# A change to a kernel

A Trainium2 kernel in Tile. Each change is traced through the code before it is run; then its result is given, and at the end why.

## The inputs

From the reference program:

~~~python
D_MODEL = 1024
BATCH = 1
SEQ = 512
DEPTH = 2
GRID_W = 64
CTX_LEN = 256
HEAD_DIM = 64
A_HEADS = 6
A_KV = 2
B_HEADS = 4
B_QK_DIM = HEAD_DIM // 2
C_HEADS = 6
C_KV = 2
MIX_WIDTH = (A_HEADS + B_HEADS + C_HEADS) * HEAD_DIM
IN_WIDTHS = (A_HEADS * HEAD_DIM, A_KV * HEAD_DIM, A_KV * HEAD_DIM,
             B_HEADS * HEAD_DIM, B_HEADS * HEAD_DIM, B_HEADS * HEAD_DIM,
             C_HEADS * HEAD_DIM, C_KV * HEAD_DIM, C_KV * HEAD_DIM)
IN_WIDTH = sum(IN_WIDTHS)
D_FF = -(-(8 * D_MODEL) // (3 * 256)) * 256
WINDOW = 128
Q_BLOCK = 128
ROPE_THETA = 10000.0
EPS = 1e-6
NEG_INF = -1e30
kernel_name = 'hybrid_parallel_heads_dit_block'
_drawn_inputs = setup_inputs
def setup_inputs(seed: int = 0) -> dict:
    key = jax.random.key(seed)
    ks = jax.random.split(key, 24)
    D = D_MODEL
    def nrm(k, shape, scale):
        return jax.random.normal(k, shape, jnp.float32) * scale
    return {
        'x': nrm(ks[0], (BATCH, SEQ, D), 1.0),
        'c': nrm(ks[1], (BATCH, D), 1.0),
        'ctx': nrm(ks[2], (BATCH, CTX_LEN, D), 1.0),
        'c_ctx': nrm(ks[3], (D,), 1.0),
        'w_ada': nrm(ks[4], (DEPTH, D, 6 * D), 0.5 * D ** -0.5),
        'b_ada': nrm(ks[5], (DEPTH, 6 * D), 0.02),
        'g_attn': 1.0 + nrm(ks[6], (DEPTH, D), 0.05),
        'g_ffn': 1.0 + nrm(ks[7], (DEPTH, D), 0.05),
        'w_in': nrm(ks[8], (DEPTH, D, IN_WIDTH), D ** -0.5),
        'g_q': 1.0 + nrm(ks[9], (DEPTH, HEAD_DIM), 0.05),
        'g_k': 1.0 + nrm(ks[10], (DEPTH, HEAD_DIM), 0.05),
        'lam_q1': nrm(ks[11], (DEPTH, B_QK_DIM), 0.1),
        'lam_k1': nrm(ks[12], (DEPTH, B_QK_DIM), 0.1),
        'lam_q2': nrm(ks[13], (DEPTH, B_QK_DIM), 0.1),
        'lam_k2': nrm(ks[14], (DEPTH, B_QK_DIM), 0.1),
        'g_subln': 1.0 + nrm(ks[15], (DEPTH, HEAD_DIM), 0.05),
        'sink_logit': nrm(ks[16], (DEPTH, C_HEADS), 0.5),
        'w_out': nrm(ks[17], (DEPTH, MIX_WIDTH, D), MIX_WIDTH ** -0.5),
        'w_ff1': nrm(ks[18], (DEPTH, D, D_FF), D ** -0.5),
        'w_ff3': nrm(ks[19], (DEPTH, D, D_FF), D ** -0.5),
        'w_ff2': nrm(ks[20], (DEPTH, D_FF, D), D_FF ** -0.5),
        'g_final': 1.0 + nrm(ks[21], (D,), 0.05),
    }
def setup_inputs(seed=0):
    import zlib
    import numpy as np
    out = dict(_drawn_inputs(seed))
    spreads = {}
    factors = {'g_attn': 7.139,
     'g_q': 8.0,
     'g_k': 8.0,
     'lam_q1': 5.791,
     'lam_k1': 8.0,
     'lam_q2': 8.0,
     'lam_k2': 8.0,
     'g_subln': 6.975,
     'sink_logit': 8.0}
    for name, (base, spread) in spreads.items():
        noise = np.random.default_rng([zlib.crc32(name.encode()), seed]).standard_normal(out[name].shape)
        drawn = base * np.exp(spread * noise) if base else spread * noise
        out[name] = jnp.asarray(drawn.astype(out[name].dtype))
    for name, factor in factors.items():
        out[name] = (out[name] * factor).astype(out[name].dtype)
    return out
~~~

## The kernel

This version passes the check below. Parts that the changes do not touch are left out, as marked.

~~~python
# ... lines 1 to 3 stand in the diff
import concourse.bass as bass
import concourse.tile as tile
from concourse import mybir
from concourse._compat import with_exitstack
F32 = mybir.dt.float32
F32R = mybir.dt.float32r
AF = mybir.ActivationFunctionType
ALU = mybir.AluOpType
AX = mybir.AxisListType
PSUM = bass.MemoryType.PSUM
DRAM = bass.MemoryType.DRAM
D = 1024
KT = 8
SEQ = 512
CTX = 256
NX = 4
NC = 2
DFF = 2816
FT = DFF // 128
EPS = 1e-6
MASKED = -1e30
# ... lines 25 to 30 stand in the diff
    tc: tile.TileContext,
    x, c, ctx_in, c_ctx, w_ada, b_ada, g_attn, g_ffn, w_in, g_q, g_k,
    lam_q1, lam_k1, lam_q2, lam_k2, g_subln, sink_logit, w_out, w_ff1, w_ff3, w_ff2, g_final,
    k_ident, k_mask, k_ones, k_ropeA, k_ropeB,
# ... lines 35 to 45 stand in the diff
    cnt = [0]
    def nm(s):
# ... lines 48 to 62 stand in the diff
        return cp.tile([128] + list(shape), dt, tag=name, name=name)
    prow = C([128], "prow")
    sp.dma_start(prow[0:8], c.rearrange("b (k p) -> (b k) p", p=128))
    sp.dma_start(prow[8:16], c_ctx.rearrange("(k p) -> k p", p=128))
    ident = C([128], "ident")
    sp.dma_start(ident, k_ident)
    sp.dma_start(prow[16:32], g_attn.rearrange("l (k p) -> (l k) p", p=128))
    sp.dma_start(prow[32:48], g_ffn.rearrange("l (k p) -> (l k) p", p=128))
    for h in range(2):
        sp.dma_start(prow[48:50, 64 * h:64 * h + 64], g_subln)
    brow = C([512], "brow")
    sp.dma_start(brow[0:24], b_ada.rearrange("l (j n) -> (l j) n", n=512))
    pcol = C([50], "pcol")
# ... lines 76 to 78 left out
    cstat = C([KT, 32], "cstat")
# ... lines 80 to 82 left out
    mhalf = C([8], "mhalf")
    pool.memset(mhalf, -0.5)
    gscr = dr.tile([2, 2, 2, 1024], F32, tag="gscr", name="gscr")
    def ada_block(l, blk):
        ps = [PT() for _ in range(4)]
        for kt in range(KT):
            ws = []
            for a in range(2):
                w = U([1024], name="wa")
                c0 = blk * 2048 + a * 1024
                sp.dma_start(w, w_ada[l, kt * 128:kt * 128 + 128, c0:c0 + 1024])
                ws.append(w)
            for g in range(4):
                pe.matmul(ps[g][32 * g:32 * g + 32, :], lhsT=cstat[:, kt, :],
                          rhs=ws[g // 2][:, (g % 2) * 512:(g % 2) * 512 + 512], start=(kt == 0), stop=False)
        for g in range(4):
            j = l * 12 + blk * 4 + g
            pe.matmul(ps[g][32 * g:32 * g + 32, :], lhsT=ident[0:24, j:j + 1].to_broadcast([24, 32]),
# ... lines 101 to 113 stand in the diff
        sc = C([2, 4, 2], "sc" + tag)
        sh = C([2, 4, 2], "sh" + tag)
        for a in range(2):
            dve.scalar_tensor_tensor(
                sc[:, a], qc[:, :, a, :], 1.0,
                gcol[:, 4 * a:4 * a + 4].rearrange("p (j o) -> p j o", o=1).to_broadcast([128, 4, 2]),
                op0=ALU.add, op1=ALU.mult)
            dve.tensor_copy(sh[:, a], qs[:, :, a, :])
        return sc.rearrange("p a j r -> p (a j) r"), sh.rearrange("p a j r -> p (a j) r")
    def gate_write(l, w, R, g0):
        for a in range(2):
            g = g0 + a
# ... lines 126 to 132 stand in the diff
        q = ada_cols(ada_block(l, 0))
        mods[l, 0] = norm_coefs(q[:, :, 0:2, :], q[:, :, 2:4, :], pcol[:, 16 + 8 * l:24 + 8 * l], f"a{l}")
    def ada_rest(l):
        R1 = ada_block(l, 1)
        q1 = ada_cols(R1)
        gate_write(l, 0, R1, 0)
        R2 = ada_block(l, 2)
# ... lines 140 to 142 left out
    def split_w(load, shape):
        st = U(shape, name="ws")
        load(st)
        hi = U(shape, F32R, name="wh")
        act.copy(hi, st)
        lo = U(shape, F32R, name="wl")
        dve.tensor_tensor(lo, st, f(hi), ALU.subtract)
        return hi, lo
    def row_rstd(xt, junk):
        ss = tiny(1)
        act.activation(junk, xt, AF.Square, accum_out=ss)
        ms = tiny(1)
        dve.tensor_scalar(ms, ss, 1.0 / D, EPS, op0=ALU.mult, op1=ALU.add)
        rs = tiny(1)
        pool.tensor_tensor(rs, ms, mhalf[:, 0:1], ALU.pow)
        return rs
    def new_hT():
        hx = [[U([2, 512], F32R, name="hx") for _ in range(2)] for _ in range(4)]
        hc = [[U([4, 256], F32R, name="hc") for _ in range(2)] for _ in range(2)]
        return hx, hc
    def norm_tile(xt, i, r, coef, hT):
# ... lines 164 to 166 left out
        rs = row_rstd(xt, xn)
        dve.tensor_scalar_mul(xn, xt, rs)
        t2 = U([8, 128], name="t2")
        for hf in range(2):
# ... lines 171 to 174 left out
            for j in range(4):
                kt = 4 * hf + j
                dve.tensor_scalar(t2[:, kt, :], t[:, 128 * j:128 * j + 128], sc[:, kt, r:r + 1], sh[:, kt, r:r + 1],
                                  op0=ALU.mult, op1=ALU.add)
# ... lines 179 to 181 left out
            parts = [(hc[a], t2[:, 4 * a:4 * a + 4, :]) for a in range(2)]
        for (hi, lo), src in parts:
            act.copy(hi[:, :, 128 * i:128 * i + 128], src)
            dve.tensor_tensor(lo[:, :, 128 * i:128 * i + 128], src, f(hi[:, :, 128 * i:128 * i + 128]), ALU.subtract)
    def h_stat(hT, r, i, kt, hl):
        hx, hc = hT
        if r == 0:
# ... lines 189 to 195 stand in the diff
        src = x[0] if r == 0 else ctx_in[0]
        sp.dma_start(t, src[128 * i:128 * i + 128, :])
        xt0[r, i] = t
    identR = C([128], "identR", F32R)
    act.copy(identR, ident)
    mst = U([384], name="mst")
    sp.dma_start(mst, k_mask)
    maskR = C([384], "maskR", F32R)
    act.copy(maskR, mst)
    ones = C([128], "ones")
    sp.dma_start(ones, k_ones)
    ropeA = C([NX, 2, 64], "ropeA")
    sp.dma_start(ropeA, k_ropeA)
    ropeB = C([NX, 2, 32], "ropeB")
    sp.dma_start(ropeB, k_ropeB)
    sinkb = C([2, 6], "sinkb")
    sp.dma_start(sinkb.rearrange("p l h -> p (l h)"), sink_logit.rearrange("(o l) h -> o (l h)", o=1).to_broadcast([128, 12]))
    nsink = C([2, 6], "nsink")
    dve.tensor_scalar_mul(nsink, sinkb, -1.0)
    gqk = C([2, 2, 64], "gqk")
    for a, src in enumerate((g_q, g_k)):
        sp.dma_start(gqk[:, :, a, :], src.rearrange("(o l) d -> o l d", o=1).to_broadcast([128, 2, 64]))
    dve.tensor_scalar_mul(gqk[:, :, 0, :], gqk[:, :, 0, :], SA)
    lamt = C([2, 2, 2, 32], "lamt")
    for a, (s1, s2) in enumerate(((lam_q1, lam_q2), (lam_k1, lam_k2))):
        for b, src in enumerate((s1, s2)):
            sp.dma_start(lamt[:, :, a, b, :], src.rearrange("(o l) d -> o l d", o=1).to_broadcast([128, 2, 32]))
    lamp = C([2, 2, 32], "lamp")
    dve.tensor_tensor(lamp, lamt[:, :, 0], lamt[:, :, 1], ALU.mult)
    lame = C([2, 2, 1], "lame")
    dve.tensor_reduce(lame, lamp, axis=AX.X, op=ALU.add)
    act.activation(lame, lame, AF.Exp)
    nlam = C([2], "nlam")
    gsub = C([2], "gsub")
    lam_init = [0.8 - 0.6 * math.exp(-0.3 * l) for l in range(2)]
    for l in range(2):
        dve.scalar_tensor_tensor(nlam[:, l:l + 1], lame[:, l, 1], -lam_init[l], lame[:, l, 0],
                                 op0=ALU.add, op1=ALU.subtract)
        dve.tensor_scalar_mul(gsub[:, l:l + 1], pcol[:, 48 + l:49 + l], 1.0 - lam_init[l])
    epsb = C([1], "epsb")
    dve.memset(epsb, EPS)
    xscr = dr.tile([NX, 128, 1024], F32, tag="xscr", name="xscr")
# ... lines 238 to 248 stand in the diff
                              ALU.mult)
        for a in range(2):
            for hf in range(2):
                gsl = gqk[:, l, a, :].rearrange("p (b h e) -> p b h e", b=2, h=2)
                for b in range(2):
                    dve.tensor_tensor(
                        ropeG[:, a, :, 1, :].rearrange("p t (b h e) -> p t b h e", b=2, h=2)[:, :, b, hf, :],
                        ropeA[:, :, 1, :].rearrange("p t (b h e) -> p t b h e", b=2, h=2)[:, :, b, hf, :],
                        gsl[:, b, 1 - hf:2 - hf, :].to_broadcast([128, NX, 16]),
                        ALU.mult)
        def proj_chunk(segs, use_tiles, evac):
            pieces = []
            for k2 in range(4):
                def load(st, k2=k2):
                    o = 0
                    for c0, n in segs:
                        sp.dma_start(st[:, :, o:o + n],
                                     w_in[l, 256 * k2:256 * k2 + 256, c0:c0 + n].rearrange("(k p) n -> p k n", p=128))
                        o += n
                pieces.append(split_w(load, [2, 512]))
            for r, i in use_tiles:
                t = PT()
                for kt in range(KT):
                    wh, wl = (p[:, kt % 2, :] for p in pieces[kt // 2])
                    for n, (hl, w) in enumerate(((0, wh), (0, wl), (1, wh))):
                        pe.matmul(t, lhsT=h_stat(hT, r, i, kt, hl), rhs=w,
                                  start=(kt == 0 and n == 0), stop=(kt == KT - 1 and n == 2))
                evac(r, i, t)
        Vx = [U([2, 4, 128], F32R, name="vx") for _ in range(4)]
        Vc = [U([4, 2, 128], F32R, name="vc") for _ in range(2)]
        def v_slot(h, kb):
            if kb < 4:
                return Vx[h // 2][:, h % 2, kb, :]
            return Vc[h // 4][:, h % 4, kb - 4, :]
        def evac_v(r, i, t):
            src = t.rearrange("p (h d) -> p h d", d=64)
            if r == 0:
                views = [(Vx[a][:, :, i, :], src[:, 2 * a:2 * a + 2, :]) for a in range(4)]
            else:
                views = [(Vc[a][:, :, i, :], src[:, 4 * a:4 * a + 4, :]) for a in range(2)]
# ... lines 289 to 294 stand in the diff
            key = (grp, r, i // 2)
            if key not in raws:
                raws[key] = U([2, 512], name="raw" + grp)
            return raws[key][:, i % 2, :]
        def rot(dst, src, tab, nh, hw, add_to=None):
            w = 4 * hw
            tb = tab.rearrange("p c (o w) -> p c o w", o=1)
            t1 = S2([nh * w], name="t1")
            dve.tensor_tensor(t1.rearrange("p (n w) -> p n w", w=w), src.rearrange("p (n w) -> p n w", w=w),
                              tb[:, 0].to_broadcast([128, nh, w]), ALU.mult)
            t2 = S2([nh * w], name="t2")
            s4 = src.rearrange("p (n b h e) -> p n b h e", b=2, h=2, e=hw)
            d4 = t2.rearrange("p (n b h e) -> p n b h e", b=2, h=2, e=hw)
            sn = tab[:, 1].rearrange("p (o b h e) -> p o b h e", o=1, b=2, h=2, e=hw)
            for hf in range(2):
                dve.tensor_tensor(d4[:, :, :, hf, :], s4[:, :, :, 1 - hf, :],
                                  sn[:, :, :, hf, :].to_broadcast([128, nh, 2, hw]), ALU.mult)
            pool.tensor_tensor(dst, t1, t2, ALU.add)
        def evac_a(r, i, t):
            dst = raw_tile("a", r, i)
# ... lines 315 to 317 left out
            dve.tensor_reduce(ss, sq.rearrange("p (h d) -> p h d", d=64), axis=AX.X, op=ALU.add)
            ms = tiny(8)
            dve.tensor_scalar(ms, ss, 1.0 / 64, EPS, op0=ALU.mult, op1=ALU.add)
            rs = tiny(8)
            pool.tensor_tensor(rs, ms, mhalf, ALU.pow)
            xn = S2([512], name="qn")
            dve.tensor_tensor(xn.rearrange("p (h d) -> p h d", d=64), t.rearrange("p (h d) -> p h d", d=64),
                              rs.rearrange("p (h o) -> p h o", o=1).to_broadcast([128, 8, 64]), ALU.mult)
            for a, (c0, nh) in enumerate(((0, 6), (384, 2))):
                if r == 0:
                    rot(dst[:, c0:c0 + 64 * nh], xn[:, c0:c0 + 64 * nh], ropeG[:, a, i], nh, 16)
                else:
                    dve.tensor_tensor(dst[:, c0:c0 + 64 * nh].rearrange("p (h d) -> p h d", d=64),
                                      xn[:, c0:c0 + 64 * nh].rearrange("p (h d) -> p h d", d=64),
                                      gqk[:, l, a:a + 1, :].to_broadcast([128, nh, 64]), ALU.mult)
        def evac_plain(grp, nq, scale, tab, nh, hw):
            def ev(r, i, t):
                dst = raw_tile(grp, r, i)
# ... lines 336 to 341 left out
        def stack_ac(grp):
# ... lines 343 to 346 left out
            for r, i in tiles:
                raw = raw_tile(grp, r, i).rearrange("p (h d) -> p h d", d=64)
                jobs = []
                if r == 0 or not last:
# ... lines 351 to 353 left out
                    for h in range(6):
                        dst = Qx[h // 2][:, h % 2] if r == 0 else Qc[h // 4][:, h % 4]
                        jobs.append((f(stq[:, h]).rearrange("p s d -> p (s d)"), dst))
                rk = raw[:, 6:8].rearrange("p h (o d) -> p h o d", o=1).to_broadcast([128, 2, 2, 64])
                stk = S2([2, 2, 2, 64], F32R, name="stk")
                act.copy(stk[:, :, 0], rk)
                dve.tensor_tensor(stk[:, :, 1], rk, f(stk[:, :, 0]), ALU.subtract)
                for g in range(2):
                    for hl in range(2):
                        dst = Kx[g][:, hl] if r == 0 else Kc[:, g, hl]
                        jobs.append((f(stk[:, g, hl]).rearrange("p o d -> p (o d)"), dst))
                run_transposes(jobs, i)
            return Qx, Qc, Kx, Kc
        def stack_b():
            Qx = [U([2, 512], F32R, name="bqx") for _ in range(4)]
            Kx = [U([2, 512], F32R, name="bkx") for _ in range(4)]
            Qc = [U([4, 256], F32R, name="bqc") for _ in range(2)] if not last else None
            Kc = [U([4, 256], F32R, name="bkc") for _ in range(2)]
            for r, i in tiles:
                raw = raw_tile("b", r, i).rearrange("p (m o d) -> p m o d", o=1, d=32)
                jobs = []
                if r == 0 or not last:
                    rq = raw[:, 0:8].to_broadcast([128, 8, 2, 32])
                    stq = U([8, 2, 2, 32], F32R, name="stbq")
                    act.copy(stq[:, :, :, 0, :], rq)
                    dve.tensor_tensor(stq[:, :, :, 1, :], rq, f(stq[:, :, :, 0, :]), ALU.subtract)
                    for m in range(8):
                        dst = Qx[m // 2][:, m % 2] if r == 0 else Qc[m // 4][:, m % 4]
                        jobs.append((f(stq[:, m]).rearrange("p o s d -> p (o s d)"), dst))
                rk = raw[:, 8:16].to_broadcast([128, 8, 2, 32])
                stk = U([8, 2, 2, 32], F32R, name="stbk")
                act.copy(stk[:, :, 0], rk)
                dve.tensor_tensor(stk[:, :, 1], rk, f(stk[:, :, 0]), ALU.subtract)
                for m in range(8):
                    dst = Kx[m // 2][:, m % 2] if r == 0 else Kc[m // 4][:, m % 4]
                    jobs.append((f(stk[:, m]).rearrange("p s o d -> p (s o d)"), dst))
                run_transposes(jobs, i)
            return Qx, Qc, Kx, Kc
        def run_transposes(jobs, i):
            for j0 in range(0, len(jobs), 4):
                t = PT()
                part = jobs[j0:j0 + 4]
# ... lines 396 to 402 stand in the diff
            if r == 0:
                if Ox[kt] is None:
                    Ox[kt] = U([2, 512], F32R, name="ox")
                dst = Ox[kt]
            else:
                if Oc[kt // 2] is None:
                    Oc[kt // 2] = U([2, 2, 256], F32R, name="oc")
                dst = Oc[kt // 2][:, kt % 2]
            act.copy(dst[:, 0, :], src)
            dve.tensor_tensor(dst[:, 1, :], src, f(dst[:, 0, :]), ALU.subtract)
        def softmax_rows(sview, P, sink=None):
            ng = tiny(1)
            dve.tensor_reduce(ng, sview, axis=AX.X, op=ALU.max, negate=True)
            if sink is not None:
# ... lines 417 to 420 left out
            act.activation(P, sview, AF.Exp, bias=ng, accum_out=rsum)
            if sink is not None:
                e = tiny(1)
                act.activation(e, ng, AF.Exp, bias=sinkb[:, l, sink:sink + 1])
                r2 = tiny(1)
                dve.tensor_tensor(r2, rsum, e, ALU.add)
                rsum = r2
            rr = tiny(1)
            dve.reciprocal(rr, rsum)
            return rr
        def pv(Ps, vslots, ncols):
            acc = PT()
            nk = len(vslots)
            for kb, vs in enumerate(vslots):
# ... lines 435 to 438 left out
                act.copy(pt[:, 0, :ncols], t[:, :ncols])
                dve.tensor_tensor(pt[:, 1, :ncols], t[:, :ncols], f(pt[:, 0, :ncols]), ALU.subtract)
                for hl in range(2):
# ... lines 442 to 444 left out
        def join(acc, o32, odd, av, ov):
            lo, hi = slice(0, 64), slice(64, 128)
# ... lines 447 to 451 left out
        def attn_a(stk):
            Qx, Qc, Kx, Kc = stk
            for hp in range(3):
                for r in range(1 if last else 2):
                    n = 512 if r == 0 else 256
                    o32 = S2([512], name="o32")
                    for h in (2 * hp, 2 * hp + 1):
# ... lines 459 to 473 left out
                        acc = pv(Ps, [v_slot(g, kb) for kb in range(0 if r == 0 else 4, 6)], n)
                        join(acc, o32, h % 2, lambda z: z[:, :n], lambda z: z[:, :n])
                    split_o(o32[:, :n], hp, r)
        def attn_b(stk):
            Qx, Qc, Kx, Kc = stk
            for hp in range(2):
                for r in range(1 if last else 2):
                    n = 512 if r == 0 else 256
                    o32 = S2([512], name="o32b")
                    for h in (2 * hp, 2 * hp + 1):
                        Ps = []
                        for i in range(n // 128):
                            k0 = 0 if r == 0 else 512
                            PP, RR = [], []
                            for mm in range(2):
                                m = 2 * h + mm
# ... lines 490 to 495 left out
                                RR.append(softmax_rows(s[:, k0:768], P[:, k0:768]))
                                PP.append(P)
                            nl = tiny(1)
                            dve.tensor_tensor(nl, RR[1], nlam[:, l:l + 1], ALU.mult)
                            dve.tensor_scalar_mul(PP[1][:, k0:768], PP[1][:, k0:768], nl)
                            dve.scalar_tensor_tensor(PP[0][:, k0:768], PP[0][:, k0:768], RR[0], PP[1][:, k0:768],
                                                     op0=ALU.mult, op1=ALU.add)
                            Ps.append((PP[0], k0))
                        acc = pv(Ps, [v_slot(2 + h, kb) for kb in range(0 if r == 0 else 4, 6)], n)
                        join(acc, o32, h % 2, lambda z: z[:, :n], lambda z: z[:, :n])
# ... lines 506 to 510 left out
                    act.activation(rt[:, :n], t[:, :n], AF.Sqrt, scale=1.0 / 64, bias=epsb)
                    rc = S2([512], name="rcb")
                    dve.reciprocal(rc[:, :n], rt[:, :n])
# ... lines 514 to 517 left out
        def attn_c(stk):
            Qx, Qc, Kx, Kc = stk
            o32 = [S2([512], name="o32c") for _ in range(3)]
            for g in range(2):
                for i in range(NX):
                    b0, b1 = max(0, i - 1), min(NX, i + 2)
                    nl = (b1 - b0) * 128
                    m0 = 0 if i > 0 else 128
                    Ps = []
# ... lines 527 to 536 stand in the diff
                        rr = softmax_rows(s[:, 256:512 + nl], P[:, 0:256 + nl], sink=h)
                        dve.tensor_scalar_mul(P[:, 0:256 + nl], P[:, 0:256 + nl], rr)
                        Ps.append((P, 0))
                    vs = [v_slot(6 + g, 4), v_slot(6 + g, 5)] + [v_slot(6 + g, b) for b in range(b0, b1)]
                    acc = pv(Ps, vs, 384)
                    for j in range(3):
                        h = 3 * g + j
                        join(acc, o32[h // 2], h % 2, lambda z: z[:, 128 * j:128 * j + 128] if z is acc else z[:, 0:128],
# ... lines 545 to 547 left out
            if last:
                return
            for hp in range(3):
                o32c = S2([512], name="o32cc")
                for h in (2 * hp, 2 * hp + 1):
                    g = h // 3
                    Ps = []
                    for i in range(NC):
                        s = PS()
                        q = Qc[h // 4][:, h % 4, 128 * i:128 * i + 128]
                        for hl in range(2):
                            pe.matmul(s[:, 0:256], lhsT=q, rhs=Kc[:, g, hl], start=(hl == 0), stop=(hl == 1))
                        P = U([256], name="Pcc")
                        rr = softmax_rows(s[:, 0:256], P, sink=h)
                        dve.tensor_scalar_mul(P, P, rr)
                        Ps.append((P, 0))
# ... lines 564 to 576 stand in the diff
        for r, i in qtiles:
            t = U([1024], name="xr")
            if r == 1:
                src = ctx_in[0, 128 * i:128 * i + 128, :]
            else:
                src = x[0, 128 * i:128 * i + 128, :] if l == 0 else xscr[i]
            sp.dma_start(t, src)
            xt[r, i] = t
        def add_gated(xv, ps, gv):
            tmp = S2([512], name="ag")
            dve.tensor_tensor(tmp, ps, gv, ALU.mult)
            dve.tensor_tensor(xv, xv, tmp, ALU.add)
        wo = []
        for kt in range(KT):
            def load(st, kt=kt):
                sp.dma_start(st, w_out[l, 128 * kt:128 * kt + 128, :])
            wo.append(split_w(load, [1024]))
        hT = None
        for r, i in qtiles:
            ps = [PT(), PT()]
            for kt in range(KT):
                for n, (ol, wl) in enumerate(((0, 0), (0, 1), (1, 0))):
                    st = (Ox[kt][:, ol, 128 * i:128 * i + 128] if r == 0
                          else Oc[kt // 2][:, kt % 2, ol, 128 * i:128 * i + 128])
                    for hf in range(2):
                        pe.matmul(ps[hf], lhsT=st, rhs=wo[kt][wl][:, 512 * hf:512 * hf + 512],
# ... lines 603 to 613 stand in the diff
        def ff_up(ft):
            ws = []
            for src in (w_ff1, w_ff3):
                def load(st, src=src):
                    sp.dma_start(st, src[l, :, 128 * ft:128 * ft + 128].rearrange("(k p) n -> p k n", p=128))
                ws.append(split_w(load, [8, 128]))
            hs = []
            for wh, wl in ws:
                s = PS()
                for kt in range(KT):
                    for n, (w, hl) in enumerate(((wh, 0), (wh, 1), (wl, 0))):
                        pe.matmul(s[:, 0:512], lhsT=w[:, kt, :], rhs=hx[kt // 2][hl][:, kt % 2, :],
                                  start=(kt == 0 and n == 0), stop=(kt == KT - 1 and n == 2))
                        if not last:
                            pe.matmul(s[:, 512:768], lhsT=w[:, kt, :], rhs=hc[kt // 4][hl][:, kt % 4, :],
                                      start=(kt == 0 and n == 0), stop=(kt == KT - 1 and n == 2))
                hs.append(s)
# ... lines 631 to 634 left out
            act.copy(gh[:, :ncol], sg[:, :ncol])
            gl = U([768], F32R, name="gl")
            dve.tensor_tensor(gl[:, :ncol], sg[:, :ncol], f(gh[:, :ncol]), ALU.subtract)
            def load2(st):
                sp.dma_start(st, w_ff2[l, 128 * ft:128 * ft + 128, :])
            return gh, gl, split_w(load2, [1024])
        def ff_down(blk, part):
            for r, i in part:
                c0 = 128 * i if r == 0 else 512 + 128 * i
                ps = [PT(), PT()]
                for b, (gh, gl, (wh, wl)) in enumerate(blk):
                    for n, (gg, w) in enumerate(((gh, wh), (gh, wl), (gl, wh))):
                        for hf in range(2):
                            pe.matmul(ps[hf], lhsT=gg[:, c0:c0 + 128], rhs=w[:, 512 * hf:512 * hf + 512],
                                      start=(b == 0 and n == 0), stop=(b == len(blk) - 1 and n == 2))
                for hf in range(2):
                    add_gated(xt[r, i][:, 512 * hf:512 * hf + 512], ps[hf],
                              (gfx if r == 0 else gfc)[:, 512 * hf:512 * hf + 512])
        prev = None
        nq = len(qtiles)
        for b in range(FT // 2):
            cur = []
            for j in range(2):
                cur.append(ff_up(2 * b + j))
                if prev is not None:
# ... lines 660 to 667 stand in the diff
            xt0 = xt
        else:
            gf = U([1024], name="gf")
            sp.dma_start(gf, g_final.rearrange("(o d) -> o d", o=1).to_broadcast([128, 1024]))
            for i in range(NX):
                y = U([1024], name="y")
# ... lines 674 to 679 stand in the diff
    t = np.arange(SEQ)
    ang = [(p.astype(np.float32)[:, None] * fr[None, :]).astype(np.float32) for p in (t // grid_w, t % grid_w)]
    cos = [np.cos(a.astype(np.float64)) for a in ang]
    sin = [np.sin(a.astype(np.float64)) for a in ang]
    tab = np.stack([np.concatenate([cos[0], cos[0], cos[1], cos[1]], 1),
                    np.concatenate([-sin[0], sin[0], -sin[1], sin[1]], 1)], 1)
    return np.ascontiguousarray(tab.reshape(NX, 128, 2, width).transpose(1, 0, 2, 3).astype(np.float32))
def _constants():
    i, j = np.arange(128)[:, None], np.arange(128)[None, :]
    left = np.where(j >= i, 0.0, MASKED)
    right = np.where(j <= i, 0.0, MASKED)
    return {
        "ident": np.eye(128, dtype=np.float32),
        "mask": np.concatenate([left, np.zeros((128, 128)), right], 1).astype(np.float32),
        "ones": np.kron(np.eye(2), np.ones((64, 64))).astype(np.float32),
# ... lines 695 to 697 left out
_INS = ['x', 'c', 'ctx', 'c_ctx', 'w_ada', 'b_ada', 'g_attn', 'g_ffn', 'w_in', 'g_q', 'g_k', 'lam_q1', 'lam_k1',
        'lam_q2', 'lam_k2', 'g_subln', 'sink_logit', 'w_out', 'w_ff1', 'w_ff3', 'w_ff2', 'g_final']
_OUTS = [((1, 512, 1024), 'float32')]
def kernel(**inputs):
    import numpy as _np
    import concourse.bacc as _bacc
    import concourse.tile as _tile
    from concourse import mybir as _mybir
    from concourse.bass_utils import run_bass_kernel_spmd as _run
    nc = _bacc.Bacc("TRN2", target_bir_lowering=False, num_devices=1)
    arrays, args = {}, []
    given = [(f"in_{n}_dram", _np.ascontiguousarray(inputs[n])) for n in _INS]
    given += [(f"const_{n}_dram", a) for n, a in _constants().items()]
    for name, a in given:
        arrays[name] = a
        args.append(nc.dram_tensor(name, a.shape, _mybir.dt.from_np(a.dtype), kind="ExternalInput").ap())
    for i, (shape, dtype) in enumerate(_OUTS):
        dt = _mybir.dt.from_np(_np.dtype(dtype))
        args.append(nc.dram_tensor(f"out_{i}_dram", shape, dt, kind="ExternalOutput").ap())
    with _tile.TileContext(nc) as tc:
        dit_block(tc, *args)
    r = _run(nc, [arrays], core_ids=[0])
    got = tuple(r.results[0][f"out_{i}_dram"] for i in range(len(_OUTS)))
    return got[0]
~~~

## The check

Each version is built for the chip and then run in the instruction-level simulator with its race detector on. The run must end, and the outputs must be finite and agree with the reference within bounds. A version can fail by a data race, a semaphore race, a deadlock, NaN or inf, wrong values, a read of memory that it has not written, or a refusal by the build. The simulator fills memory that was never written with NaN and refuses most reads of bytes that still belong to an earlier tile. Tile gives a tile its slot at its first write; tiles of one tag take their slots in the order in which the code first writes them, while other ready work may be reordered; a deadlock over slots is found when the kernel is built.

## Change 1, to the kernel above

~~~diff
--- before.py
+++ after.py
@@ -1,3 +1,4 @@
+import heapq
 import math
 from contextlib import ExitStack
 import numpy as np
@@ -25,6 +26,289 @@
 A0, B0, C0 = 0, 640, 1408
 SA = 0.125
 SB = 32.0 ** -0.5
+NU, NS, NY = 42, 6, 24
+class _Op:
+    __slots__ = ("eng", "call", "deps", "cost", "tiles", "pos", "dma", "users", "left", "ready", "end", "name", "prio", "alts", "tag")
+class _Queue:
+    def __init__(self, plan, eng):
+        self.plan, self.eng = plan, eng
+    def __getattr__(self, method):
+        def record(*args, **kw):
+            self.plan.record(self.eng, method, args, kw)
+        return record
+class Plan:
+    AFTER = {"pe": 0.197, "act": 0.14, "dve": 0.128, "pool": 0.07, "sp": 0.9}
+    def __init__(self, nc):
+        self.nc = nc
+        self.real = {"pe": nc.tensor, "act": nc.scalar, "dve": nc.vector, "pool": nc.gpsimd, "sp": nc.sync}
+        self.ops, self.acc, self.tile_tag, self.bufs = [], {}, {}, {}
+        self.first, self.last, self.alloc = {}, {}, {}
+        self.ext = set()
+        self.shift = 0
+        self.label = ""
+    def queue(self, eng):
+        return _Queue(self, eng)
+    def tile(self, pool, bufs, shape, dt, tag, name):
+        t = pool.tile(shape, dt, tag=tag, name=name)
+        self.tile_tag[t.tensor.name] = tag
+        self.bufs[tag] = bufs
+        return t
+    @staticmethod
+    def region(ap):
+        shape = ap.tensor.shape
+        dims = [(s, n) for s, n in ap.ap]
+        if ap.space == DRAM:
+            lo = ap.offset
+            hi = lo + sum(s * (n - 1) for s, n in dims) + 1
+            size = int(np.prod(shape))
+            g = max(1, -(-size // 256))
+            a, b = lo // g, (hi - 1) // g
+            return ((1 << (b - a + 1)) - 1) << a
+        row = int(np.prod(shape[1:]))
+        g = max(1, row // 64)
+        p0, f0 = divmod(ap.offset, row)
+        p1 = p0 + dims[0][1]
+        starts = [f0]
+        inner = 1
+        free = sorted(dims[1:], reverse=True)
+        while free and free[-1][0] <= inner:
+            s, n = free.pop()
+            inner = max(inner, s * (n - 1) + inner)
+        for s, n in free:
+            starts = [a + s * k for a in starts for k in range(n)]
+        cols = 0
+        for a in starts:
+            i, j = a // g, (a + inner - 1) // g
+            cols |= ((1 << (j - i + 1)) - 1) << i
+        m = 0
+        for q in range(p0 // 32, (p1 - 1) // 32 + 1):
+            m |= cols << (130 * q)
+        return m
+    @staticmethod
+    def is_ap(a):
+        return hasattr(a, "ap") and hasattr(a, "tensor")
+    def cost(self, eng, method, args, kw):
+        out = args[0]
+        n = int(np.prod(out.shape[1:]))
+        src = args[1] if len(args) > 1 and self.is_ap(args[1]) else None
+        if method == "dma_start":
+            return int(np.prod(out.shape)) * 4 / 360e3
+        if eng == "pe":
+            if method == "transpose":
+                return 0.109
+            rhs = kw["rhs"]
+            n = rhs.shape[-1]
+            if rhs.dtype == F32R:
+                return max(n, 256) / 2400 + 0.003 if n >= 256 else 0.213
+            cyc = n * 4 / 2400 if n > 64 else 0.426
+            return cyc + 0.003 if out.shape[0] > 32 else n / 2400 + 0.016
+        if method == "tensor_reduce":
+            n = int(np.prod(args[1].shape[1:]))
+        aps = [a for a in list(args) + list(kw.values()) if self.is_ap(a)]
+        psum = any(a.space == PSUM for a in aps)
+        if eng == "dve":
+            rate = 0.96
+            if not psum and method in ("tensor_copy", "tensor_scalar", "tensor_scalar_mul"):
+                rate = 1.92
+            if method == "reciprocal":
+                rate = 0.96
+            extra = sum(0.06 for a in args[2:] if self.is_ap(a) and method.startswith("tensor_scalar"))
+            return n / rate / 1000 + 0.066 + extra
+        if eng == "act":
+            extra = sum(0.06 for k in ("bias", "scale") if self.is_ap(kw.get(k)))
+            if self.is_ap(kw.get("accum_out")):
+                extra += 0.09
+            return n / 1200 + (0.052 if psum else 0.094) + extra
+        if eng == "pool":
+            if method == "memset":
+                return n / 1200 + 0.06
+            if len(args) > 3 and args[3] == ALU.pow:
+                return n * 198 / 1200 + 0.1
+            return n * (2.5 if method == "tensor_tensor" else 4.0) / 1200 + 0.1
+        raise AssertionError(method)
+    def record(self, eng, method, args, kw):
+        op = _Op()
+        alts = eng.split("|")
+        op.alts = [(e, m, self.cost(e, m, args, kw)) for e, m in
+                   ((e, {"copy": {"act": "copy", "dve": "tensor_copy", "pool": "tensor_copy"}[e]}.get(method, method)
+                     if method == "copy" else method) for e in alts)]
+        op.eng = alts[0]
+        op.call = (args, kw)
+        op.pos = len(self.ops)
+        op.prio = op.pos + self.shift
+        op.tag = self.label
+        op.dma = method == "dma_start"
+        writes = [args[0]] + ([kw["accum_out"]] if self.is_ap(kw.get("accum_out")) else [])
+        reads = [a for a in list(args[1:]) + [v for k, v in kw.items() if k != "accum_out"] if self.is_ap(a)]
+        deps, tiles = set(), set()
+        todo = []
+        for aps, wr in ((reads, False), (writes, True)):
+            for ap in aps:
+                name = ap.tensor.name
+                if name in self.ext:
+                    continue
+                m = self.region(ap)
+                ws, rs = self.acc.setdefault(name, ([], []))
+                for o, mm in ws:
+                    if mm & m:
+                        deps.add(o)
+                if wr:
+                    for o, mm in rs:
+                        if mm & m:
+                            deps.add(o)
+                todo.append((name, m, wr))
+                if name in self.tile_tag:
+                    tiles.add(name)
+        for name, m, wr in todo:
+            ws, rs = self.acc[name]
+            if wr:
+                ws[:] = [(o, mm) for o, mm in ws if mm & ~m] + [(op.pos, m)]
+                rs[:] = [(o, mm) for o, mm in rs if mm & ~m]
+            else:
+                rs.append((op.pos, m))
+        deps.discard(op.pos)
+        op.deps = deps
+        for t in tiles:
+            self.first.setdefault(t, op.pos)
+            self.last[t] = op.pos
+        op.tiles = tiles
+        self.ops.append(op)
+    def schedule(self):
+        ops = self.ops
+        n = len(ops)
+        for op in ops:
+            op.users, op.left, op.ready, op.end = [], len(op.deps), 0.0, None
+        for op in ops:
+            for d in op.deps:
+                ops[d].users.append(op)
+        n_acc = {}
+        for op in ops:
+            for t in op.tiles:
+                n_acc[t] = n_acc.get(t, 0) + 1
+        level = {tag: np.zeros(n + 1, np.int32) for tag in self.bufs}
+        for t, a in self.first.items():
+            level[self.tile_tag[t]][a:self.last[t] + 1] += 1
+        for tag, lv in level.items():
+            if lv.max() > self.bufs[tag]:
+                raise ValueError(f"{tag}: {lv.max()} tiles alive of {self.bufs[tag]} at {ops[int(lv.argmax())].tag}")
+        slots = {tag: [0.0] * b for tag, b in self.bufs.items()}
+        t_end = {t: 0.0 for t in n_acc}
+        free_at = {e: 0.0 for e in self.real}
+        dma_free = 0.0
+        table = None
+        cand = {e: [] for e in self.real}
+        frontier = 0
+        done = [False] * n
+        order = []
+        def add(op):
+            for e, m, c in op.alts:
+                heapq.heappush(cand[e], (op.prio, op.pos, m, c))
+        for op in ops:
+            if op.left == 0:
+                add(op)
+        while len(order) < n:
+            best = None
+            for e in sorted(free_at, key=free_at.get):
+                t0 = free_at[e]
+                if best is not None and t0 > best[0]:
+                    break
+                keep, pick, soon = [], None, None
+                heap = cand[e]
+                seen, full = 0, set()
+                while heap and seen < 60:
+                    item = heapq.heappop(heap)
+                    op = ops[item[1]]
+                    if done[item[1]]:
+                        continue
+                    keep.append(item)
+                    seen += 1
+                    at = max(t0, op.ready)
+                    ok = True
+                    for e2, _, c2 in op.alts:
+                        if e2 != e and max(free_at[e2], op.ready) + c2 < at + item[3]:
+                            ok = False
+                    if not ok:
+                        continue
+                    need = {}
+                    for t in op.tiles:
+                        if t not in self.alloc:
+                            need.setdefault(self.tile_tag[t], []).append(t)
+                    for tag, ts in need.items():
+                        if tag in full:
+                            ok = False
+                            break
+                        if len(slots[tag]) < len(ts):
+                            ok = False
+                            break
+                        at = max(at, sorted(slots[tag])[len(ts) - 1])
+                        lv = level[tag]
+                        a = frontier
+                        b = min(self.first[t] for t in ts)
+                        if b > a and lv[a:b].max() + len(ts) > self.bufs[tag]:
+                            ok = False
+                            full.add(tag)
+                            break
+                    if not ok:
+                        continue
+                    if at <= t0 + 1e-9:
+                        pick = (at, item)
+                        break
+                    if soon is None or at < soon[0] - 1e-9:
+                        soon = (at, item)
+                for it in keep:
+                    heapq.heappush(heap, it)
+                got = pick or soon
+                if got is not None and (best is None or got[0] < best[0]):
+                    best = (got[0], e, got[1])
+            if best is None:
+                raise ValueError("no instruction can go next")
+            at, e, (_, pos, method, c) = best
+            op = ops[pos]
+            done[pos] = True
+            for t in op.tiles:
+                if t in self.alloc:
+                    continue
+                tag = self.tile_tag[t]
+                i = min(range(len(slots[tag])), key=lambda k: slots[tag][k])
+                slots[tag].pop(i)
+                self.alloc[t] = min(frontier, self.first[t])
+                level[tag][self.alloc[t]:self.first[t]] += 1
+            if op.dma:
+                free_at[e] = at + 0.06
+                begin = max(at + 1.4, dma_free)
+                dma_free = begin + c
+                op.end = dma_free + self.AFTER["sp"]
+                free_at[e] = max(free_at[e], at + 0.5)
+            else:
+                free_at[e] = at + c
+                op.end = at + c + self.AFTER[e]
+            op.name = (e, method, at, c)
+            order.append(op)
+            for t in op.tiles:
+                t_end[t] = max(t_end[t], op.end)
+                n_acc[t] -= 1
+                if n_acc[t] == 0:
+                    tag = self.tile_tag[t]
+                    slots[tag].append(t_end[t])
+                    level[tag][self.alloc[t]:self.last[t] + 1] -= 1
+            while frontier < n and done[frontier]:
+                frontier += 1
+            for u in op.users:
+                u.left -= 1
+                if op.name[0] == "pe" and u.eng == "pe":
+                    u.ready = max(u.ready, at + c)
+                else:
+                    u.ready = max(u.ready, op.end + (0.08 if u.eng == "pe" else 0.0))
+                if u.left == 0:
+                    add(u)
+        return order
+    def issue(self, order):
+        out = []
+        for op in order:
+            e, method = op.name[:2]
+            args, kw = op.call
+            out.append(getattr(self.real[e], method)(*args, **kw))
+        return out
 @with_exitstack
 def dit_block(
     ctx: ExitStack,
@@ -35,11 +319,16 @@
     out,
 ):
     nc = tc.nc
-    act, dve, pe, pool, sp = nc.scalar, nc.vector, nc.tensor, nc.gpsimd, nc.sync
+    plan = Plan(nc)
+    plan.ext = {a.tensor.name for a in (
+        x, c, ctx_in, c_ctx, w_ada, b_ada, g_attn, g_ffn, w_in, g_q, g_k, lam_q1, lam_k1, lam_q2, lam_k2,
+        g_subln, sink_logit, w_out, w_ff1, w_ff3, w_ff2, g_final, k_ident, k_mask, k_ones, k_ropeA, k_ropeB, out)}
+    act, dve, pe, pool, sp = (plan.queue(e) for e in ("act", "dve", "pe", "pool", "sp"))
+    ad, dp, dap = plan.queue("act|dve"), plan.queue("dve|pool"), plan.queue("dve|act|pool")
     cp = ctx.enter_context(tc.tile_pool(name="cp", bufs=1))
-    up = ctx.enter_context(tc.tile_pool(name="up", bufs=42))
-    sm = ctx.enter_context(tc.tile_pool(name="sm", bufs=6))
-    ty = ctx.enter_context(tc.tile_pool(name="ty", bufs=16))
+    up = ctx.enter_context(tc.tile_pool(name="up", bufs=NU))
+    sm = ctx.enter_context(tc.tile_pool(name="sm", bufs=NS))
+    ty = ctx.enter_context(tc.tile_pool(name="ty", bufs=NY))
     pS = ctx.enter_context(tc.tile_pool(name="pS", bufs=2, space=PSUM))
     pT = ctx.enter_context(tc.tile_pool(name="pT", bufs=4, space=PSUM))
     dr = ctx.enter_context(tc.tile_pool(name="dr", bufs=1, space=DRAM))
@@ -48,15 +337,15 @@
         cnt[0] += 1
         return f"{s}{cnt[0]}"
     def U(shape, dt=F32, name="u"):
-        return up.tile([128] + list(shape), dt, tag="u", name=nm(name))
+        return plan.tile(up, NU, [128] + list(shape), dt, "u", nm(name))
     def S2(shape, dt=F32, name="s"):
-        return sm.tile([128] + list(shape), dt, tag="s", name=nm(name))
+        return plan.tile(sm, NS, [128] + list(shape), dt, "s", nm(name))
     def tiny(n, name="t"):
-        return ty.tile([128, n], F32, tag="y", name=nm(name))
+        return plan.tile(ty, NY, [128, n], F32, "y", nm(name))
     def PT():
-        return pT.tile([128, 512], F32, tag="T", name=nm("pT"))
+        return plan.tile(pT, 4, [128, 512], F32, "T", nm("pT"))
     def PS():
-        return pS.tile([128, 1024], F32, tag="S", name=nm("pS"))
+        return plan.tile(pS, 2, [128, 1024], F32, "S", nm("pS"))
     def f(ap):
         return ap.bitcast(F32)
     def C(shape, name, dt=F32):
@@ -101,13 +390,13 @@
                       rhs=brow[0:24, :], start=False, stop=True)
         R = S2([512], name="R")
         for g in range(4):
-            (act.copy if g % 2 else dve.tensor_copy)(R[32 * g:32 * g + 32, :], ps[g][32 * g:32 * g + 32, :])
+            ad.copy(R[32 * g:32 * g + 32, :], ps[g][32 * g:32 * g + 32, :])
         return R
     def ada_cols(R):
         t = PT()
         for j in range(4):
             pe.transpose(t[:, 128 * j:128 * j + 128], R[:, 128 * j:128 * j + 128], ident)
-        q = ty.tile([128, 4, 4, 2], F32, tag="cols", name=nm("cols"), bufs=4)
+        q = C([4, 4, 2], nm("cols"))
         dve.tensor_copy(q, t.rearrange("p (j g r) -> p j g r", j=4, r=32)[:, :, :, 0:2])
         return q
     def norm_coefs(qs, qc, gcol, tag):
@@ -126,7 +415,7 @@
             sp.dma_start(gscr[l, w, :, 512 * a:512 * a + 512], R[32 * g:32 * g + 2, :])
     def gate_read(l, w, r):
         gt = U([1024], name="gate")
-        sp.dma_start(gt, gscr[l, w, r:r + 1, :].partition_broadcast(128) if False else gscr[l, w, r:r + 1, :].to_broadcast([128, 1024]))
+        sp.dma_start(gt, gscr[l, w, r:r + 1, :].to_broadcast([128, 1024]))
         return gt
     mods = {}
     def ada_attn(l):
@@ -189,7 +478,9 @@
             return hx[kt // 2][hl][:, kt % 2, 128 * i:128 * i + 128]
         return hc[kt // 4][hl][:, kt % 4, 128 * i:128 * i + 128]
     tiles = [(0, i) for i in range(NX)] + [(1, i) for i in range(NC)]
+    plan.label = "ada0"
     ada_attn(0)
+    plan.label = f"x0"
     xt0 = {}
     for r, i in tiles:
         t = U([1024], name="x")
@@ -238,11 +529,13 @@
     for l in range(2):
         last = l == 1
         qtiles = tiles if not last else tiles[:NX]
+        plan.label = f"normA{l}"
         hT = new_hT()
         for r, i in tiles:
             norm_tile(xt0[r, i], i, r, mods[l, 0], hT)
         xt0 = {}
-        ropeG = cp.tile([128, 2, NX, 2, 64], F32, tag="ropeG", name=f"ropeG{l}")
+        plan.label = f"rope{l}"
+        ropeG = plan.tile(cp, 1, [128, 2, NX, 2, 64], F32, "ropeG", f"ropeG{l}")
         for a in range(2):
             dve.tensor_tensor(ropeG[:, a], ropeA,
                               gqk[:, l, a:a + 1, :].rearrange("p (o q) d -> p o q d", o=1).to_broadcast([128, NX, 2, 64]),
@@ -289,6 +582,7 @@
             for dst, s in views:
                 act.copy(dst[:, :, 0:64], s)
                 dve.tensor_tensor(dst[:, :, 64:128], s, f(dst[:, :, 0:64]), ALU.subtract)
+        plan.label = f"projV{l}"
         proj_chunk([(512, 128), (1152, 256), (1920, 128)], tiles, evac_v)
         raws = {}
         def raw_tile(grp, r, i):
@@ -396,7 +690,7 @@
                 for j, (src, _) in enumerate(part):
                     pe.transpose(t[:, 128 * j:128 * j + 128], src, ident)
                 for j, (_, dst) in enumerate(part):
-                    (act.copy if j % 2 else dve.tensor_copy)(dst[:, 128 * i:128 * i + 128], t[:, 128 * j:128 * j + 128])
+                    ad.copy(dst[:, 128 * i:128 * i + 128], t[:, 128 * j:128 * j + 128])
         Ox = [None] * 8
         Oc = [None] * 4
         def split_o(src, kt, r, c0=0, n=None):
@@ -527,10 +821,10 @@
                     for h in range(3 * g, 3 * g + 3):
                         s = PS()
                         q = Qx[h // 2][:, h % 2, 128 * i:128 * i + 128]
-                        pe.matmul(s[:, 512:512 + nl], lhsT=identR, rhs=maskR[:, m0:m0 + nl], start=True, stop=False)
                         for hl in range(2):
                             pe.matmul(s[:, 512:512 + nl], lhsT=q, rhs=Kx[g][:, hl, 128 * b0:128 * b1],
-                                      start=False, stop=(hl == 1))
+                                      start=(hl == 0), stop=False)
+                        pe.matmul(s[:, 512:512 + nl], lhsT=identR, rhs=maskR[:, m0:m0 + nl], start=False, stop=True)
                         for hl in range(2):
                             pe.matmul(s[:, 256:512], lhsT=q, rhs=Kc[:, g, hl], start=(hl == 0), stop=(hl == 1))
                         P = U([640], name="Pc")
@@ -564,13 +858,21 @@
                     acc = pv(Ps, [v_slot(6 + g, 4), v_slot(6 + g, 5)], 256)
                     join(acc, o32c, h % 2, lambda z: z[:, :256], lambda z: z[:, :256])
                 split_o(o32c[:, :256], 5 + hp, 1)
+        plan.label = f"projA{l}"
         proj_chunk([(A0, 512)], tiles, evac_a)
+        plan.label = f"projB{l}"
         proj_chunk([(B0, 512)], tiles, evac_plain("b", 256, SB, ropeB, 16, 8))
+        plan.label = f"projC{l}"
         proj_chunk([(C0, 512)], tiles, evac_plain("c", 384, SA, ropeA, 8, 16))
+        plan.label = f"attA{l}"
         attn_a(stack_ac("a"))
+        plan.label = f"adaR{l}"
         ada_rest(l)
+        plan.label = f"attB{l}"
         attn_b(stack_b())
+        plan.label = f"attC{l}"
         attn_c(stack_ac("c"))
+        plan.label = f"out{l}"
         gx = gate_read(l, 0, 0)
         gc = gate_read(l, 0, 1) if not last else None
         xt = {}
@@ -603,11 +905,13 @@
                                   start=(kt == 0 and n == 0), stop=(kt == KT - 1 and n == 2))
             for hf in range(2):
                 add_gated(xt[r, i][:, 512 * hf:512 * hf + 512], ps[hf], (gx if r == 0 else gc)[:, 512 * hf:512 * hf + 512])
+        plan.label = f"normF{l}"
         hx = [[U([2, 512], F32R, name="hx") for _ in range(2)] for _ in range(4)]
         hc = [[U([4, 256], F32R, name="hc") for _ in range(2)] for _ in range(2)] if not last else None
         hT = (hx, hc)
         for r, i in qtiles:
             norm_tile(xt[r, i], i, r, mods[l, 1], hT)
+        plan.label = f"ffn{l}"
         gfx = gate_read(l, 1, 0)
         gfc = gate_read(l, 1, 1) if not last else None
         ncol = 768 if not last else 512
@@ -660,8 +964,11 @@
                     ff_down(prev, qtiles[:nq // 2] if j == 0 else qtiles[nq // 2:])
             prev = cur
         if not last:
+            plan.label = f"ada1"
             ada_attn(1)
+        plan.label = f"ffE{l}"
         ff_down(prev, qtiles)
+        plan.label = f"end{l}"
         if not last:
             for i in range(NX):
                 sp.dma_start(xscr[i], xt[0, i])
@@ -674,6 +981,9 @@
                 rs = row_rstd(xt[0, i], y)
                 dve.scalar_tensor_tensor(y, xt[0, i], rs, gf, op0=ALU.mult, op1=ALU.mult)
                 sp.dma_start(out[0, 128 * i:128 * i + 128, :], y)
+    order = plan.schedule()
+    with tc.manual_schedule():
+        plan.issue(order)
 def _rope_table(width, grid_w=64):
     half = width // 4
     fr = np.float32(10000.0) ** (-np.arange(half, dtype=np.float32) / np.float32(half))
~~~

### Trace

1. Hunks in order.
 - Import of `heapq`.
 - New `_Op`, `_Queue`, `Plan`, with `NU, NS, NY = 42, 6, 24`. Instructions are recorded, given dependencies, list-scheduled, then issued.
 - Engine names become recording queues. `ty` goes from 16 to 24 buffers.
 - `U`, `S2`, `tiny`, `PT`, `PS` go through `plan.tile` (tags u, s, y, T, S).
 - The `R` copies in `ada_block` become `ad.copy`. `cols` leaves `ty` for `C(...)`, one tag each.
 - `gate_read` drops a dead branch. Labels are added.
 - `ropeG` goes through `plan.tile(cp, 1, ...)`.
 - The copies in `run_transposes` become `ad.copy`.
 - `attn_c` moves the mask matmul from first to last in its group.
 - The end gets `plan.schedule()` and `plan.issue` under `tc.manual_schedule()`.

2. Does recording keep each operand? `record` stores `args, kw`, and `issue` calls `getattr(self.real[e], method)(*args, **kw)`. Printed calls discard their results, so a `None` return is harmless. For `ad.copy`, alternatives are `("act","copy")` and `("dve","tensor_copy")`, both reading PSUM and writing SBUF. Neither alternative is gpsimd, which cannot touch PSUM. `dp` and `dap` have no printed use.

3. Can `region` be too small and lose a dependency? Take `ps[g][32g:32g+32, :]`: row 512, g 8, `p0 = 32g`, one quadrant, 64 column bits. Take `Vx[a][:, :, i, 0:64]` of shape [2,4,128]: row 1024, g 16, dims (512,2),(1,64). The step-1 dim gives inner 64; the 512 dim expands to two starts. For i = 3 the starts are 384 and 896, bits 24-27 and 56-59, which is exact. A step-0 broadcast leaves inner unchanged. The most bits a row needs is 127 (row 127, g 1), below the 130 stride, so quadrants do not mix. Partitions round outward to 32. Every rounding enlarges the mask, which only adds edges.

4. Does pruning lose edges? `ws[:] = [... if mm & ~m] + [(op.pos, m)]` drops a writer only if wholly inside the new mask. The new writer already has an edge to it, since `mm & m` was tested first. A later reader meets the new writer and inherits the order. The same holds for dropped readers. In-place `tensor_tensor(xv, xv, tmp)` appends its read, then its write removes it; `deps.discard(op.pos)` guards self-edges.

5. DRAM: `gscr` has 8192 elements, g 32. The write `gscr[l, w, :, 512a:...]` spans lo to lo+1024+511, a superset of its bytes; the `gate_read` read intersects it. `xscr` has g 2048 and each tile is 131072 elements, so 64 bits. Writes at `end0` precede the layer-1 reads by an edge. Inputs in `plan.ext` are read only, and `out` is written in four disjoint blocks. Tile tracks the same accesses again in issue order, so the semaphores follow the issued order.

6. Can reordering break PSUM accumulation? Matmuls of one group write one region, hence chain through write edges. In `ff_up` the groups at 0:512 and 512:768 are unordered against each other but lie in different banks of the 4 KiB tile. In `attn_c` 256:512 is bank 0 and 512:512+nl is bank 1. The Trainium skill's PSUM page says a `first_mm` clears bits over one 2 KiB bank × written quadrants, so neither group clears the other. Four transposes into one `PT` accumulate nothing, so their mutual order is free. The `ada_block` groups have a tile each. The matmul lines of `pv` are left out.

7. Mask move: the first matmul is now `Kx[g]` with `start=(hl == 0), stop=False`, then hl=1, then the mask with `stop=True`. All write the same columns: i=0, b0=0, b1=2, nl=256, m0=128; i=1, nl=384, m0=0; i=3, b0=2, b1=4, nl=256, m0=0. Masked scores become score + -1e30 and stay about -1e30 and finite; the exponential gives 0. Unmasked ones add 0. `softmax_rows` reads 256:512+nl, all written.

8. Can the planner stall? The lowest unissued op, at `frontier`, has all dependencies done and the lowest `prio` (shift is 0), so it tops its heap. With `first == frontier` the `b > a` test is skipped, and earlier tiles were admitted only if `lv[a:b].max() + len(ts) <= bufs`. Thus a slot remains. For two-way ops, the alternative ending earliest is never rejected, since the test is strict. Ops claiming two new tiles, such as `P` and `rsum`, use different tags.

9. Does `schedule` raise "tiles alive"? It counts in program order. The output phase in layer 0: wo 16, st 1, Ox 8, Oc 4, xt 6, gates 2 = 37. FFN: xt 6, hx 8, hc 4, gates 2 = 20; prev 8, first cur 4, two weight pairs 4, then sg and gh, gl and a few more: about 38 to 41 of 42. PSUM: `ada_block` holds 4 T, all copied to `R` before `ada_cols` takes one; `ff_down` holds 2. `ff_up` holds 2 S. `ropeG1` starts after the last use of `ropeG0`. The rest of `ff_up` is partly left out, so the exact peak cannot be formed; the old kernel first-wrote the same tiles in this order with the same 42.

10. Can issue deadlock over slots? A planned tile takes a slot only after another's `n_acc` reached 0, meaning all its accessors already stand earlier in `order`. `pool.tile` calls now all precede the issue, but the slot goes at first write. One linear order satisfies both data and slot waits, so no cycle exists. Under-estimated times alter speed only.

11. Space: `ty` gains 8 small buffers; `cols` takes six tiles of 128 bytes. u is 42 × 4096 = 172032, s about 12288, and the printed constants near 20000, all under about 208 KiB with several KiB spare.

12. Names: `nm("t")` at count 1500 and `nm("t1")` at count 500 both spell "t1500". `tile_tag` and `acc` key on `t.tensor.name`. If such names merged, a tag would be overwritten and slots miscounted. The printed lines do not show whether the tensor name is made unique. The old kernel drew the same names and built, which fits uniqueness but proves nothing about it. This stays a small risk.

13. Other build risks: `tc.manual_schedule()` is a method whose definition is not printed. `cost` wants `kw["rhs"]` and a positional output; every printed call supplies them.

14. Weighing: no certain fault was found. The riskiest new access is a slot reused after global reordering. It is closed by `if n_acc[t] == 0` before `slots[tag].append(t_end[t])`, together with the conservative `region`. The forecast is a pass, with remaining doubt on slot accounting or the build.

Verdict before the run: it passes the check (chance of passing: 83 in 100).

### Result

The version passed the check.

## Why change 1 passed

A near version deadlocked:

~~~text
DeadlockException: Deadlock detected!
Tile pT77_175 (needed by I-4294, InstMatmult from kernel.py::306) is waiting for a slot of tag 'T' of pool 'pT' (bufs=4); all of that tag's slots are held by pT104_203, pT105_204, pT106_205, pT71_169.
If the tiles on a line above must be live at the same time, raise bufs= for their tag or give some of them another tag.
  line 1023, in kernel: with _tile.TileContext(nc) as tc:
~~~

From that version to this one (the hunks that bear on the fault; 7 others are left out):

~~~diff
--- before.py
+++ after.py
@@ -169,5 +169,4 @@
         deps.discard(op.pos)
         op.deps = deps
-        op.first = [t for t in tiles if t not in self.first]
         for t in tiles:
             self.first.setdefault(t, op.pos)
@@ -232,7 +231,7 @@
                         continue
                     need = {}
-                    for t in op.first:
-                        tag = self.tile_tag[t]
-                        need.setdefault(tag, []).append(t)
+                    for t in op.tiles:
+                        if t not in self.alloc:
+                            need.setdefault(self.tile_tag[t], []).append(t)
                     for tag, ts in need.items():
                         if tag in full:
@@ -267,5 +266,7 @@
             op = ops[pos]
             done[pos] = True
-            for t in op.first:
+            for t in op.tiles:
+                if t in self.alloc:
+                    continue
                 tag = self.tile_tag[t]
                 i = min(range(len(slots[tag])), key=lambda k: slots[tag][k])
~~~

The new list scheduler is the easiest place to break. A slot goes at a tile's first write in issued order, by the task's rule, so the plan must charge it there. In `run_transposes`, `pe.transpose(t[:, 128 * j:128 * j + 128], src, ident)` writes disjoint columns. The planner has no edge between them, so a later one may be issued first when its `src` is ready first.

This version asks for a slot with `if t not in self.alloc` over `op.tiles`, and books it under the same test. Whichever access is issued first pays.

The near version took tiles from `op.first`, fixed while recording as the program's first toucher. A later access issued ahead of it passed with no slot test and no booking. The plan then counted a slot as free that the build had given away.

Its message fits: `pT77_175`, needed by I-4294, waits while `pT104_203`, `pT105_204`, `pT106_205` and `pT71_169` hold all four `T` slots. Which tile slipped in uncounted is not named; transposes of one tile are the likely source. Seven other hunks differ and are not printed. They may change the order, but a plan that books every slot correctly tolerates any such order. That those edits alone would not cure the deadlock is not run.

On a chip. No chip run of this version is shown, and a pass in the simulator leaves that open.

The trace in hindsight. The forecast was right. Step 10 decided it, with step 8: slots return at `n_acc[t] == 0` and one linear order serves data and slots. It is incomplete. It says the slot goes at first write, yet never quotes `if t not in self.alloc`, the line that makes the plan charge there. Its argument, as worded, would have cleared the near version too. Step 9's "about 38 to 41" is a guess: the printed lines give 20 + 8 + 4 + 4 + 1 = 37 while a weight is split, and the `sg` lines are left out. Step 11's six `cols` tiles also rest on left-out lines. The result settles the tiles-alive check, the space and `manual_schedule`. Step 12's doubt did no harm; names such as `pT77_175` suggest a unique suffix.

To carry over. When a hand-written scheduler reorders accesses and also models pool slots, check that it charges each tile at whichever access is issued first, not at the one recorded first in program order.
